# A change to a kernel

A Trainium2 kernel in raw Bass. Each change is traced through the code before it is run; then its result is given, and at the end why.

## The inputs

From the reference program:

~~~python
D_MODEL = 1024
BATCH = 1
SEQ = 1024
DEPTH = 1
DN_HEAD_DIM = 128
DN_WIDTH = D_MODEL // 2
DN_HEADS = DN_WIDTH // DN_HEAD_DIM
SHORT_CONV = 4
GLA_VAL_DIM = 128
GLA_WIDTH = D_MODEL - DN_WIDTH
GLA_HEADS = GLA_WIDTH // GLA_VAL_DIM
GLA_KEY_DIM = GLA_VAL_DIM // 2
GLA_GATE_RANK = 16
GLA_TAU = 16.0
MIX_WIDTH = DN_WIDTH + GLA_WIDTH
IN_SPLITS = (DN_WIDTH, DN_WIDTH, DN_WIDTH, DN_WIDTH, DN_HEADS, DN_HEADS,
             GLA_HEADS * GLA_KEY_DIM, GLA_HEADS * GLA_KEY_DIM, GLA_WIDTH, GLA_WIDTH, GLA_GATE_RANK)
IN_WIDTH = sum(IN_SPLITS)
CHUNK = 64
D_FF = 2816
FFN_CONV = 3
ALPHA = (2.0 * DEPTH) ** 0.25
BETA_INIT = (8.0 * DEPTH) ** -0.25
EPS = 1e-6
_first_inputs = first_inputs
_narrow_inputs = first_inputs
N_ATTN_HEADS = 8
HEAD_DIM = 64
ATTN_WIDTH = N_ATTN_HEADS * HEAD_DIM
N_RG_BLOCKS = 8
RG_WIDTH = 512
RG_BLOCK = RG_WIDTH // N_RG_BLOCKS
MIX_WIDTH_2 = ATTN_WIDTH + RG_WIDTH
IN_COLS = 3 * ATTN_WIDTH + 2 * RG_WIDTH
BAND_BLOCK = 64
CONV_WIDTH = 4
def setup_inputs(seed=0):
    out = dict(first_inputs(seed))
    for name, value in second_inputs(seed + 1).items():
        if name != "x":
            out[name + "_2"] = value
    return out
def setup_inputs(seed=0):
    import zlib
    import numpy as np
    out = dict(_drawn_inputs(seed))
    spreads = {}
    factors = {'norm_mix_g_2': 2.737,
     'conv_b_2': 3.43,
     'rg_a_b_2': 8.0,
     'rg_x_b_2': 8.0,
     'norm_cross_g_2': 8.0,
     'norm_mem_g_2': 8.0,
     'norm_mlp_g_2': 8.0}
    for name, (base, spread) in spreads.items():
        noise = np.random.default_rng([zlib.crc32(name.encode()), seed]).standard_normal(out[name].shape)
        drawn = base * np.exp(spread * noise) if base else spread * noise
        out[name] = __import__('jax').numpy.asarray(drawn.astype(out[name].dtype))
    for name, factor in factors.items():
        out[name] = (out[name] * factor).astype(out[name].dtype)
    return out
~~~

## The kernel

This version passes the check below. Parts that the changes do not touch are left out, as marked.

~~~python
import math
from contextlib import ExitStack
import concourse.bass as bass
from concourse import mybir
F32 = mybir.dt.float32
F32R = mybir.dt.float32r
I32 = mybir.dt.int32
ALU = mybir.AluOpType
ACT = mybir.ActivationFunctionType
AX = mybir.AxisListType.X
P = 128
BANK = 512
D = 1024
KD = D // P
T = 1024
NT = T // P
HALVES = T // BANK
EPS = 1e-6
ALPHA = 2.0 ** 0.25
H4 = 4
# ... lines 21 to 26 left out
NGC = T // GC
# ... lines 28 to 39 left out
SPLITS = 3
# ... lines 41 to 62 left out
    def at(self, name, *key):
        if self.known is None:
            return self.sem(name), 1
        return self.sem(name), self.known[(name, *key)]
# ... lines 67 to 97 left out
def half(h):
    return slice(h * BANK, (h + 1) * BANK)
# ... lines 100 to 110 left out
def projections(k, stage, w, c0, n_cols, split=False, scale=None):
    for c in range(n_cols // P):
        p = k.panel(stage, (c,), rows_of(w, 0, D, c0 + c * P, P), split, scale)
# ... lines 114 to 116 left out
def token_products(k, stage, w, c0, halves, n_k, n_tiles=NT, scale=None):
    for h in halves:
        for k0 in range(0, n_k, 2):
            rows = None if scale is None else (scale, h)
            p = k.panel(stage, (h, k0), rows_of(w, k0 * P, 2 * P, c0 + h * BANK, BANK), False, rows)
# ... lines 122 to 128 left out
def grouped_products(k, stage, w, n_k, between, groups=GROUPS, banks=GROUP_BANKS, resident=False, split=False, made=()):
    held, made = {}, list(made)
    for group, tiles in enumerate(groups):
        number = 0
        for k0 in range(0, n_k, 2):
            for h in range(HALVES):
                p = held.get((h, k0))
                if p is None:
                    p = made.pop(0) if made else \
                        k.panel(stage, (group, h, k0), rows_of(w, k0 * P, 2 * P, h * BANK, BANK), split)
# ... lines 139 to 149 left out
def in_turn(steps, lag):
    out, at = [], [-lag * n for n in range(len(steps))]
    while any(at[n] < len(s) for n, s in enumerate(steps)):
        for n, s in enumerate(steps):
# ... lines 154 to 159 left out
DELTA_BANKS = {"decay": ("g_row", "g_col"), "scores": ("kk", "kq", "vt", "kt"),
# ... lines 161 to 182 left out
def ada_steps(k, part, ring):
    steps = []
    for n in range(2):
        for k2 in range(KD // 2):
            def mult(n=n, k2=k2):
                p = k.panel("ada", (part, n, k2),
                            rows_of(k.dram["w_ada"][0], 2 * k2 * P, 2 * P, part * D + n * BANK, BANK), False)
# ... lines 190 to 199 left out
def piece_steps(k, stage, w, c0, c, ring, after=(), halves=range(HALVES)):
    steps, panel = [], []
    for h in halves:
        for q in range(4):
            def mult(h=h, q=q):
                if not panel:
                    panel.append(k.panel(stage, (c,), rows_of(w, 0, D, c0 + c * P, P), False))
# ... lines 207 to 220 left out
def schedule(k):
# ... lines 222 to 275 left out
    for m, steps in enumerate(dense):
# ... lines 277 to 288 left out
    for c, part in enumerate((GT_A, SH_F, SC_F, None)):
# ... lines 290 to 295 left out
    for m, (_, n, s) in enumerate(steps):
# ... lines 297 to 309 left out
    for c in range(4):
        p = k.panel("gg", (c, 1), rows_of(w_in, 0, D, O_GG + c * P, P), False)
# ... lines 312 to 335 left out
    def up_panel(c, g):
        return k.panel("up", (c, g), rows_of(w_up, 0, D, c * P + g * FF, P), True)
# ... lines 338 to 358 left out
    for i in range(NFF // 2):
# ... lines 360 to 368 left out
        ps = [k.panel("down", (i, h), rows_of(w_down, i * 2 * P, 2 * P, h * BANK, BANK), True, (1, h)) for h in range(2)]
# ... lines 370 to 390 left out
    def ck(c):
        p = k.panel("ck", (c,), rows_of(d["w_ck_2"][0], 0, D, c * P, P), False)
        k.banks.take(("ck", c), (0, 1))
        k.unit("ck", c, p, used=p, last=("ck", c))
    def cv(k0):
        p = k.panel("cv", (0, k0), rows_of(d["w_cv_2"][0], k0 * P, 2 * P, 0, BANK), False)
# ... lines 397 to 400 left out
    def rg_panels(i):
        return [k.panel("rg", (i, g), rows_of(w_in2, 0, D, i * P + 1536 + g * 512, P), True) for g in range(2)]
# ... lines 403 to 442 left out
    for i in range(4):
# ... lines 444 to 448 left out
        else:
            first = [k.panel("v", (0, k0), rows_of(w_in2, k0 * P, 2 * P, 1024, BANK), True) for k0 in range(0, KD, 2)]
# ... lines 451 to 505 left out
    made = [k.panel("w_out", (0, h, 0), rows_of(d["w_out_2"][0], 0, 2 * P, h * BANK, BANK), True) for h in range(2)]
# ... lines 507 to 531 left out
    ps = [k.panel("cq", (c,), rows_of(d["w_cq_2"][0], 0, D, c * P, P), True) for c in range(CROSS)]
# ... lines 533 to 570 left out
    def first_panels():
        first_in.extend(k.panel("mlp_in", (0, c), rows_of(w_mi, 0, D, c * P, P), True) for c in range(4))
# ... lines 573 to 587 left out
    for i in range(NFF2 // 4):
        ps = first_in if i == 0 else [k.panel("mlp_in", (i, c), rows_of(w_mi, 0, D, (i * 4 + c) * P, P), True)
# ... lines 590 to 600 left out
        for u in range(2):
            ps = [k.panel("mlp_out", (i, u, h), rows_of(w_mo, (i * 4 + u * 2) * P, 2 * P, h * BANK, BANK), True)
# ... lines 603 to 606 left out
    first, second, third = (0, 1, 2, 3), (4, 5), (6, 7)
# ... lines 608 to 612 left out
    for h in range(2):
        last_out(h, first)
    norm_start(k, "norm_final", first)
    last_out(0, second)
    finals((0, 1), first)
    last_out(1, second)
    finals((2,), first)
    for n in second:
        k.unit("squares", "norm_final", n)
    for h in range(2):
        last_out(h, third)
    for n in third:
        k.unit("squares", "norm_final", n)
    finals((3,), first)
    k.unit("deviation", "norm_final", 4, 8)
    finals((4, 5, 6, 7), second)
def norm_start(k, s, tiles):
    for n in tiles:
        k.unit("moments" if s in (0, 1, 2) else "squares", s, n)
    k.unit("deviation", s, tiles[0], tiles[-1] + 1)
def norm_apply(k, s, n, tiles):
    if s != 2:
        slots = (2, 3) if s == "norm_mem" else (0, 1, 2, 3)
        slot = slots[k.xhat_turn.get(s, 0) % len(slots)]
        k.xhat_turn[s] = k.xhat_turn.get(s, 0) + 1
        k.xhat_use[(s, n)] = slot, k.xhat_last.get(slot)
        k.xhat_last[slot] = s, n
    k.unit("norm_apply", s, n, tiles[0])
def norm_features(k, s, tiles, ring, chunks):
    for j in chunks:
        k.banks.take(("feat", s, tiles[0], j), ring)
    if tiles not in k.feat_groups.setdefault(s, []):
        k.feat_groups[s].append(tiles)
    k.unit("norm_features", s, tiles, chunks)
def memory(k, nc, stack):
    names = {}
    def place(name, shape, dt=F32, at=None):
        nonlocal top
        size = 4
        for n in shape[1:]:
            size *= n
        size = -(-size // 32) * 32
        if at is None:
            at, top = top, top + size
        names[name] = names.get(name, 0) + 1
        unique = name if names[name] == 1 else f"{name}_{names[name]}"
        assert at + size <= limit, (name, at, size)
        return nc.alloc_sbuf_tensor_at(unique, list(shape), dt, offset=at)
    top, limit = 20608, 229344
    k.ident, k.ones, k.upper = (place(n, [P, P]) for n in ("ident", "ones", "upper"))
    k.cols = place("cols", [P, k.n_vt * P])
    k.in_scale, k.in_bias = place("in_scale", [P, 2, KD]), place("in_bias", [P, 2, KD])
    k.eps_col, k.eps_q, k.one = place("eps_col", [P, 1]), place("eps_q", [P, 1]), place("one_col", [P, 1])
    k.quads = place("quads", [P, 1])
    k.stats, k.moments = place("stats", [P, 2, 2, 6]), place("moments", [P, NT + 2, 2])
    k.rstd, k.newton = place("rstd", [P, NT + 2]), place("newton", [P, 2, NT + 2])
    k.log_a = place("log_a", [P, NT, 2 * H4])
    k.cond, k.mod_col = place("cond", [P, KD]), place("mod_col", [P, 4, KD])
    k.w_rab, k.ab = place("w_rab", [P, KD, RANK + 8]), place("ab", [P, NT, 8])
    k.heads, k.ab_tmp = place("heads", [P, 2, 4]), place("ab_tmp", [P, NT, 8])
    k.taps, k.g_last = place("taps", [P, 12, 4]), place("g_last", [P, 2, 2, 2])
    k.ffn_taps = place("ffn_taps", [P, 2, NFF, 4])
    k.params, k.npar = place("params", [P, 4, 11]), place("npar", [P, 4, 2])
    k.lam, k.lam_sp = place("lam", [P, 8]), place("lam_sp", [P, 8])
    k.inv_freq = place("inv_freq", [P, 1])
    k.c_stat = place("c_row_stat", [P, C_AHEAD + 3, 4])
    first_panel = top
    k.panels = [place(f"panel{n}", [P, D]) for n in range(SLOTS)]
    rows = top
    k.norm_rows = place("norm_rows", [P, 2, D])
    late = top
    k.gate_row = place("gate_row", [P, 2, D])
    k.masks, k.chunk_mask = place("masks", [P, 7, P]), place("chunk_mask", [P, P])
    start = top
    k.ft, k.mixed = place("ft", [P, KD, T]), place("mixed", [P, 8, T])
    after_ft = start + 4 * KD * T
    k.v_feat, k.g_v = place("v_feat", [P, 4, T]), place("g_v", [P, NT, BANK])
    k.xhat0 = place("xhat_ln0", [P, NT, D], at=after_ft)
    k.x_in = place("x_in", [P, NT, D], at=after_ft + 4 * 8 * T)
    second = top
# ... lines 693 to 698 stand in the diff
    k.rab, k.keep, k.w_g2 = place("rab", [RANK + 8, T]), place("keep", [P, BANK]), place("w_g2", [RANK, 2 * P])
    k.st_g = place("st_g", [P, H4, P])
    k.k_inv, k.kd_tok = place("k_inv", [P, 4, P]), place("kd_tok", [P, 2, P])
    k.at_g, k.sq_g = place("at_g", [P, 4, P]), place("sq_g", [P, 4, P])
    k.kd, k.e_down, k.e_up = (place(n, [P, 2, P]) for n in ("k_dec", "e_down", "e_up"))
    top = second
    k.z = place("z", [P, 4, T])
    k.state = place("state", [P, H4, P], at=rows)
    k.mod_part = place("mod_part", [P, BANK], at=rows + 4 * BANK * 3)
    k.mod_first = [place(f"mod_first{n}", [P, BANK], at=late + 4 * BANK * n) for n in range(4)]
# ... lines 709 to 715 stand in the diff
        t.q = place(f"qd{u}", [P, H4, P])
        t.rhs, t.lt = place(f"rhs{u}", [P, H4, P]), place(f"lt{u}", [P, H4, P])
        t.ltm = t.vnew = place(f"ltm_vnew{u}", [P, H4, P])
# ... lines 719 to 724 stand in the diff
    k.cos_w, k.sin_w = place("cos_out", [P, BANK], at=early(2, 64)), place("sin_out", [P, BANK], at=early(2, 2048 + 64))
    k.masks_w = place("masks_out", [P, 5, WINDOW], at=early(3, 64))
    k.dist_i = place("dist_i", [P, 3, WINDOW], I32, at=early(4, 1024 + 64))
    k.dist, k.near = place("dist", [P, 3, WINDOW], at=early(5, 64)), place("near", [P, 3, WINDOW], at=early(6, 64))
    k.count, k.pos_i = place("count", [P, 2, WINDOW], at=early(6, 3072 + 64)), place("pos_i", [P, BANK], I32, at=early(7, 1024 + 64))
    k.resid = place("resid", [P, NT, D], at=limit - 4 * NT * D)
# ... lines 731 to 738 stand in the diff
    k.ft2 = [place(f"ft_{n}", [P, KD, T], F32R, at=at(b)) for n, b in (("hi", 0), ("lo", 12))]
    k.ffn_hid = [[place(f"ffn_hid{n}_{x}", [P, T], F32R, at=at(8 + 2 * n + m)) for m, x in enumerate(("hi", "lo"))]
                 for n in range(2)]
# ... lines 742 to 758 stand in the diff
    k.v_near = place("v_near", [P, NT, HEADS, HD + 1])
    k.v_class = place("v_class", [P, CLASSES, 2, HEADS, HD + 1])
    k.k_feat = place("k_feat", [P, PAIRS, T])
    k.near_masks = place("near_masks", [P, 5, WINDOW])
    k.resid2 = place("resid2", [P, NT, D], at=at(16))
    k.scores = [place(f"scores{n}", [P, BANK], at=at(n // 2, 2048 * (n % 2))) for n in range(2 * AHEAD + 2)]
    k.p_t = [place(f"p_t{n}", [P, 4, P], at=at(3 + n // 2, 2048 * (n % 2))) for n in range(4)]
    k.heads_out = [place(f"heads_out{n}", [P, 2, 4, 4, HD], at=x) for n, x in enumerate((at(5), rows))]
    k.row_stat = [place(f"row_stat{n}", [P, 2, 8, 2, 4], at=at(7, 512 * n)) for n in range(2)]
# ... lines 768 to 774 stand in the diff
    top = at(12)
    k.c_scores = [place(f"c_scores{n}", [P, MEM]) for n in range(C_AHEAD + 3)]
    k.p_tc = [place(f"p_tc{n}", [P, MEM // P, BANK]) for n in range(2)]
    k.ft3 = [place(f"ftm_{n}", [P, KD, T], F32R, at=at(b)) for n, b in (("hi", 0), ("lo", 30))]
    k.mlp_hid = [[place(f"mlp_hid{n}_{x}", [P, T], F32R, at=at((8, 10, 24, 26)[n] + m)) for m, x in enumerate(("hi", "lo"))]
                 for n in range(4)]
    k.high3 = [place(f"panelm_hi{n}", [P, D], F32R, at=at(12 + n)) for n in range(SPLITS)]
    k.mlp_act = [place(f"mlp_act{n}", [P, BANK], at=late + 4 * BANK * n) for n in range(2)]
    k.mlp_sq = [place(f"mlp_square{n}", [P, BANK], at=late + 4 * BANK * (2 + n)) for n in range(2)]
    k.bank = [stack.enter_context(nc.psum_tensor(f"bank{n}", [P, BANK], F32)) for n in range(8)]
class Shared(Kernel):
    def __init__(self, nc, dram, known, stack):
        self.nc, self.dram, self.stack = nc, dram, stack
        self.signals, self.banks = Signals(nc, stack, known), Banks()
        self.order, self.panel_list, self.split_list = [], [], []
        self.split_index, self.release, self.last_use, self.resident = {}, {}, {}, set()
        self.slot, self.slot_before, self.slot_user, self.ring_turn = [], [], {}, {}
        self.high_at, self.high_before = {}, {}
        self.feat_groups = {}
        self.xhat_turn, self.xhat_use, self.xhat_last = {}, {}, {}
        self.first_col, self.n_rows = {}, 0
        for name in VECTORS:
            self.first_col[name] = self.n_rows
            self.n_rows += dram[name].size() // P
        self.n_vt = -(-self.n_rows // P)
        self.loads = []
        for name in VECTORS:
            rows, at, n, done = flat_rows(dram[name]), self.first_col[name], dram[name].size() // P, 0
            while done < n:
                t, row = divmod(at + done, P)
                take = min(n - done, P - row)
                self.loads.append((t, row, take, rows[done:done + take, :]))
                done += take
        memory(self, nc, stack)
        schedule(self)
    def col(self, name, n=0, count=1):
        return self.cols[:, self.first_col[name] + n:self.first_col[name] + n + count]
    def panel(self, stage, key, src, split, scale=None):
        p = len(self.panel_list)
        slot = self.in_ring(tuple(range(4 if stage in WIDE else SLOTS)))
        self.slot.append(slot)
        self.slot_before.append(self.slot_user.get(slot))
        self.slot_user[slot] = p
        if split:
            self.split_index[p] = len(self.split_index)
            self.split_list.append(p)
            if stage in ("w_out", "cq"):
                high = self.in_ring((4, 5, "more 0", "more 1"))
            elif stage in WIDE:
                high = self.in_ring((4, 5))
            else:
                high = self.in_ring(tuple(f"{stage[:3] == 'mlp'} {n}" for n in range(SPLITS)))
            self.high_at[p], self.high_before[p] = high, self.slot_user.get(high)
            self.slot_user[high] = p
        self.panel_list.append((stage, src, split, scale))
        return p
    def in_ring(self, ring):
        n = self.ring_turn.get(ring, 0)
        self.ring_turn[ring] = n + 1
        return ring[n % len(ring)]
    def unit(self, name, *args, used=None, last=None):
        if used is not None:
            self.release[used] = last
            self.last_use[used] = len(self.order)
        self.order.append((name, args, used))
    def passed(self, p, index, high=False):
        before = self.high_before[p] if high else self.slot_before[p]
        return before is None or self.last_use[before] < index
    def released(self, lane, p):
        return ("panel_used", p) if self.release[p] is None else lane.filled(*self.release[p])
    def quadrants(self, part, n):
        if part in (SH_A, SC_A):
            return self.mod_first[n + 2 * (part == SC_A)], None
        if part == GT_F:
            return self.mod_last, (GT_F, 0) if n else None
        before = (part, 0) if n else {GT_A: None, SH_F: (GT_A, 1), SC_F: (SH_F, 1)}[part]
        return self.mod_part, before
    def view(self, p):
        _, src, _, _ = self.panel_list[p]
        return self.panels[self.slot[p]][:].rearrange("p (a b) -> p a b", a=src.shape[1])
    def halves_of(self, p):
        stage, src, _, _ = self.panel_list[p]
        if self.high_at[p] in (4, 5):
            high = self.low[self.high_at[p]]
        elif stage in ("w_out", "cq"):
            high = self.high_more[int(self.high_at[p].split()[1])]
        else:
            high = (self.high3 if stage.startswith("mlp") else self.high)[int(self.high_at[p].split()[1])]
        return [x[:].rearrange("p (a b) -> p a b", a=src.shape[1]) for x in (high, self.low[self.slot[p]])]
class Program(Lane):
# ... lines 865 to 892 left out
    def xhat_free(self, s, n):
# ... lines 894 to 898 left out
        return self.k.xhat[slot]
# ... lines 900 to 911 left out
    def run(self, steps):
        for index, (name, args, used) in enumerate(self.k.order):
# ... lines 914 to 918 left out
def tensor_program(k):
# ... lines 920 to 962 left out
    def norm_features(s, tiles, chunks):
        for j in chunks:
            ps = free("feat", s, tiles[0], j)
            for i, n in enumerate(tiles):
                pe.wait_ge("normed" if s in (0, 1) else "scaled", s, n)
                src = k.xhat0[:, n, :] if s == 0 else k.xhat[k.xhat_use[(s, n)][0]]
                m = te.transpose(ps[:, tile(i)], src[:, tile(j)], k.ident[:])
            fill(m, "feat", s, tiles[0], j)
    def wide(ps, lhs, rhs, start, stop):
        pairs = [(lhs[0], rhs[0])] + ([(lhs[0], rhs[1]), (lhs[1], rhs[0])] if len(lhs) > 1 else [])
        for j, (a, b) in enumerate(pairs):
# ... lines 974 to 1052 left out
    def per_head(key, lhs, rhs_of, width=P):
        ps = free(*key)
        for h in range(H4):
            m = te.matmul(ps[:, tile(h)], lhs(h), rhs_of(h), start=True, stop=True)
        fill(m, *key)
    def turned(key, src):
        ps = free(*key)
        for h in range(H4):
            m = te.transpose(ps[:, tile(h)], src(h), k.ident[:])
        fill(m, *key)
    def delta(n, s):
# ... lines 1064 to 1067 left out
        if s == "decay":
            pe.wait_ge("decay_dve", "log_a")
            per_head(("delta", n, "g_row"), lambda h: k.log_a[:, n, h:h + 1].broadcast_to([P, P]), lambda h: k.upper[:])
            ps = free("delta", n, "g_col")
            fill(te.matmul(ps[:, 0:H4], k.upper[:], k.log_a[:, n, 0:H4], start=True, stop=True), "delta", n, "g_col")
# ... lines 1073 to 1082 left out
        elif s.startswith("left"):
# ... lines 1084 to 1090 left out
            for h in range(H4):
                m = te.matmul(ps[:, h * GC:(h + 1) * GC], t.ltm[:, h, :], blocks(t.inv, lv, 0)[:, h], start=True, stop=True)
            fill(m, "delta", n, s)
        elif s.startswith("right"):
# ... lines 1095 to 1103 left out
            for h in range(H4):
# ... lines 1105 to 1111 left out
            if lv < 6:
                ps = free("delta", n, s, "x")
                for h in range(H4):
# ... lines 1115 to 1124 left out
        elif s == "out":
# ... lines 1126 to 1128 left out
            for h in range(H4):
# ... lines 1130 to 1236 left out
    def score(t):
# ... lines 1238 to 1242 left out
        if n == 0:
            near = [(T - HD, 0, HD), (0, HD, WINDOW - HD)]
# ... lines 1245 to 1248 left out
        for k0, c0, count in near:
            for hb, rows in enumerate(heads):
                te.matmul(banks[hb][:, c0:c0 + count], k.mix2[rows, pair, tile(n)],
                          k.k_feat[rows, pair, k0:k0 + count], start=True, stop=True)
        for hb, rows in enumerate(heads):
# ... lines 1254 to 1336 left out
def vector_program(k):
    dve = k.nc.vector
    v = Program(k, dve)
    ID4 = spread(k.ident[:], 1, H4)
# ... lines 1341 to 1357 left out
    v.before = before
# ... lines 1359 to 1416 left out
    def deviation(s, n0, n1):
# ... lines 1418 to 1428 left out
        did(dve.tensor_scalar(x, var, 1.0 if centred else 1.0 / D, EPS, ALU.mult, ALU.add), "var")
# ... lines 1430 to 1456 left out
    def norm_scale_rows(s, n):
        v.wait_ge("normed", s, n)
        v.wait_ge("rows_scaled", s)
        x = k.xhat[k.xhat_use[(s, n)][0]]
        dve.tensor_tensor(k.resid[:, n, :], x[:], k.norm_rows[:, 0, :], ALU.mult).then_inc(*v.new("rows_applied", s, n))
    def norm_features(s, tiles, chunks):
# ... lines 1463 to 1466 left out
        for j in chunks:
# ... lines 1468 to 1477 left out
            elif s == 1:
                x = k.feat_part[j % 2][:, 0:n]
# ... lines 1480 to 1491 left out
        for j in chunks:
            if s == 1 and j % 2 == 0:
                v.wait_ge("ft_hi", s, tiles[0], j)
                dve.tensor_tensor(k.ft2[1][:, j, cols], k.feat_part[0][:, 0:n], k.ft2[0][:, j, cols].bitcast(F32),
# ... lines 1496 to 1521 left out
    def piece_out(stage, c, h):
# ... lines 1523 to 1530 left out
        dve.tensor_scalar(out, pre[:, h * BANK:(h + 1) * BANK], k.taps[:, c, 0:1], None, ALU.mult).then_inc(
            *v.new("conv_tap", c, h, 0))
        for j in range(1, 4):
            v.wait_ge("conv_tap", c, h, j - 1)
            dve.scalar_tensor_tensor(out, pre[:, j + h * BANK:j + (h + 1) * BANK], k.taps[:, c, j:j + 1], out, ALU.mult,
# ... lines 1536 to 1608 left out
    def delta(n, s):
# ... lines 1610 to 1615 left out
        def heads(key):
            return v.bank(*key)[:].rearrange("p (h c) -> p h c", h=H4)
        if s == "decay":
            if n > 1:
                v.wait_ge(*v.evicted("delta", n - 2, "st"))
            v.wait_ge(*v.filled("delta", n, "g_col"))
            g_col = v.bank("delta", n, "g_col")[:, 0:H4]
            dve.tensor_copy(t.g_col[:, 4, :], g_col)
            evict(dve.tensor_tensor(t.g_col[:, 0, :], g_col, k.log_a[:, n, H4:2 * H4], ALU.subtract), "delta", n, "g_col")
        elif s == "rest":
            v.wait_ge(*v.evicted("delta", n, "g_row"))
            v.wait_ge(*v.evicted("delta", n, "g_col"))
            did(dve.tensor_tensor(t.decay[:], t.g_row[:], spread(t.g_col[:, 0, :], 2, P), ALU.subtract), "minus")
            did(dve.tensor_tensor(t.g_col[:, 2, :], t.g_row[:, :, P - 1], t.g_col[:, 0, :], ALU.subtract), "end")
            done("minus")
            did(dve.tensor_scalar(t.decay[:], t.decay[:], 0.0, None, ALU.min), "min")
        elif s == "scores":
            v.wait_ge("delta_act", n, "decay")
            did(dve.tensor_tensor(t.decay[:], t.decay[:], spread(k.upper[:], 1, H4), ALU.mult), "decay")
# ... lines 1635 to 1639 left out
            evict(dve.tensor_tensor(words(t.lt), v.bank("delta", n, "kk")[:], words(t.decay), ALU.mult),
                  "delta", n, "kk")
            v.wait_ge(*v.filled("delta", n, "kq"))
            evict(dve.tensor_tensor(words(t.at), v.bank("delta", n, "kq")[:], words(t.decay), ALU.mult),
                  "delta", n, "kq")
            v.wait_ge(*v.evicted("delta", n, "kk"))
            did(dve.tensor_tensor(t.ltm[:], t.lt[:], spread(k.masks[:, 0, :], 1, H4), ALU.mult), "ltm")
# ... lines 1647 to 1653 left out
            evict(dve.tensor_tensor(t.inv[:], ID4, heads(("delta", n, "lt")), ALU.subtract), "delta", n, "lt")
        elif s.startswith("right"):
            lv = int(s[5:])
            def half_bank(what):
                ps = v.bank("delta", n, s, what)[:, 0:H4 * GC]
                return ps.rearrange("p (h n c) -> p h n c", h=H4, c=1 << lv)
# ... lines 1660 to 1671 left out
            else:
                x = t.inv_t[0:GC, :, GC:P]
                ps = v.bank("delta", n, s, "xt")[0:GC, 0:H4 * GC].rearrange("p (h c) -> p h c", h=H4)
                evict(dve.tensor_tensor(x, x, ps, ALU.subtract), "delta", n, s, "xt")
            if lv == 6:
                v.wait_ge(*v.evicted("delta", n, "kt"))
                v.wait_ge("delta_act", n, "end")
                did(dve.tensor_tensor(t.ktok[:], t.ktok[:], spread(t.g_col[:, 2, :], 2, P), ALU.mult), "ktok")
        elif s == "carry":
# ... lines 1681 to 1683 left out
            evict(dve.tensor_tensor(t.rhs[:], heads(("delta", n, "ks")), spread(t.g_col[:, 1, :], 2, P), ALU.mult),
# ... lines 1685 to 1688 left out
        elif s == "out":
            v.wait_ge(*v.filled("delta", n, "o"))
            did(dve.tensor_tensor(k.state[:], k.state[:], spread(t.g_col[:, 3, :], 2, P), ALU.mult), "state")
            v.wait_ge(*v.filled("delta", n, "st"))
            done("state")
            evict(dve.tensor_tensor(words(k.state), words(k.state), v.bank("delta", n, "st")[:], ALU.add),
                  "delta", n, "st")
        elif s == "norm":
            v.wait_ge("delta_act", n, "rms")
            evict(dve.scalar_tensor_tensor(k.mixed[:, 0:4, tok], heads(("delta", n, "o")), k.col("dn_norm_g"), t.sq[:],
                                           ALU.mult, ALU.mult), "delta", n, "o")
# ... lines 1700 to 1776 left out
    def up(c, g, h, p):
# ... lines 1778 to 1785 left out
        dve.tensor_scalar(out, pre[:, 1 + h * BANK:1 + (h + 1) * BANK], w[:, 0:1], w[:, 3:4], ALU.mult,
                          ALU.add).then_inc(*v.new("ffn_tap", c, g, h, 0))
        for j in range(1, 3):
            v.wait_ge("ffn_tap", c, g, h, j - 1)
            dve.scalar_tensor_tensor(out, pre[:, 1 + j + h * BANK:1 + j + (h + 1) * BANK], w[:, j:j + 1], out,
# ... lines 1791 to 1803 left out
    def rg_params():
# ... lines 1805 to 1814 left out
        dve.memset(k.u_in[:, 0:2], 0.0)
        dve.memset(k.u_in[:, 2 + T:3 + T], 0.0).then_inc(*v.new("rg_dve", "params"))
    def rg_in(i, g, h, p):
# ... lines 1818 to 1828 left out
        dve.tensor_scalar(k.uc[:], k.u_in[:, 0:T], par[:, 0:1], par[:, 4:5], ALU.mult, ALU.add).then_inc(
            *v.new("rglru_dve", i, "tap", 0))
        for j in range(1, 4):
            v.wait_ge("rglru_dve", i, "tap", j - 1)
            dve.scalar_tensor_tensor(k.uc[:], k.u_in[:, j:j + T], par[:, j:j + 1], k.uc[:], ALU.mult,
# ... lines 1834 to 2029 left out
def scalar_program(k):
# ... lines 2031 to 2061 left out
    def before(index, used):
        if used is None or not k.panel_list[used][2]:
            return
        while split_turn[0] < len(splits) and split_turn[0] <= k.split_index[used] + (3 if k.panel_list[used][0] in ("w_out", "cq") else SPLITS - 1) and \
# ... lines 2066 to 2069 left out
    a.before = before
# ... lines 2071 to 2086 left out
    def norm_features(s, tiles, chunks):
# ... lines 2088 to 2091 left out
        for j in chunks:
# ... lines 2093 to 2095 left out
            if s == 1:
                a.wait_ge(*a.evicted(*key))
                act.activation(k.ft2[0][:, j, cols], k.feat_part[j % 2][:, 0:n], ACT.Copy).then_inc(*a.new("ft_hi", *key[1:]))
# ... lines 2099 to 2144 left out
        dst, before = k.quadrants(i, n)
# ... lines 2146 to 2153 left out
    def piece_out(stage, c, h):
        if stage == "qkv":
# ... lines 2156 to 2159 left out
            evict(act.copy(k.pre[c % 2][:, 3 + h * BANK:3 + (h + 1) * BANK], a.bank(stage, c, h)[:]), stage, c, h)
# ... lines 2161 to 2193 left out
    def delta(n, s):
# ... lines 2195 to 2202 left out
        elif s == "rest":
            a.wait_ge("delta_dve", n, "min")
            did(act.activation(t.decay[:], t.decay[:], ACT.Exp), "decay")
            act.activation(t.g_col[:, 1, :], t.g_col[:, 4, :], ACT.Exp)
            act.activation(t.g_col[:, 2, :], t.g_col[:, 2, :], ACT.Exp)
            did(act.activation(t.g_col[:, 3, :], t.g_row[:, :, P - 1], ACT.Exp), "end")
# ... lines 2209 to 2219 left out
        elif s.startswith("left"):
            a.wait_ge(*a.evicted("delta", n, "kq"))
            a.wait_ge(*a.filled("delta", n, s))
            ps = a.bank("delta", n, s)[:, 0:H4 * GC]
            evict(act.copy(blocks(t.prod, int(s[4:]), 0), ps.rearrange("p (h n c) -> p h n c", h=H4, c=1 << int(s[4:]))),
# ... lines 2225 to 2269 left out
    def up(c, g, h, p):
# ... lines 2271 to 2274 left out
        evict(act.activation(k.ffn_in[g][:, 3 + h * BANK:3 + (h + 1) * BANK], a.bank("up", c, g, h)[:], ACT.Copy),
# ... lines 2276 to 2288 left out
    def rg_in(i, g, h, p):
        a.wait_ge(*a.filled("rg", i, g, h))
        if g == 0:
# ... lines 2292 to 2294 left out
            evict(act.copy(k.u_in[:, 2 + h * BANK:2 + (h + 1) * BANK], a.bank("rg", i, g, h)[:]), "rg", i, g, h)
# ... lines 2296 to 2380 left out
def gpsimd_program(k):
# ... lines 2382 to 2396 left out
    def before(index, used):
        if used is None or used not in worked:
            return
        while turn[0] < len(worked) and turn[0] <= worked.index(used) + SPLITS - 1 and \
# ... lines 2401 to 2408 left out
    g.before = before
# ... lines 2410 to 2452 left out
    def norm_features(s, tiles, chunks):
# ... lines 2454 to 2456 left out
        for j in chunks:
            if j % 2:
                g.wait_ge("ft_hi", s, tiles[0], j)
                pool.tensor_tensor(k.ft2[1][:, j, cols], k.feat_part[1][:, 0:len(tiles) * P],
# ... lines 2461 to 2468 left out
    def delta(n, s):
        t = k.delta[n % 2]
        if s.startswith("left"):
# ... lines 2472 to 2477 left out
            pool.tensor_tensor(t.ltm[:], t.lt[:], spread(k.masks[:, lv, :], 1, H4), ALU.mult).then_inc(
# ... lines 2479 to 2532 left out
    def wrap():
        g.features_ready("norm_mix", NT)
        for x, w in zip(k.ft4, k.wrapped):
            pool.tensor_copy(w[:, :, 0:HD], x[:, :, T - HD:T])
# ... lines 2537 to 2552 left out
def sync_program(k):
# ... lines 2554 to 2569 left out
    sp.before = before
# ... lines 2571 to 2577 left out
    def norm_rows(s):
# ... lines 2579 to 2587 left out
        for n, name in enumerate(names):
# ... lines 2589 to 2591 left out
    def rab_load():
        w_in = d["w_in"][0]
        for n, (dst, src) in enumerate(((k.w_rab[:, :, 0:RANK], rows_of(w_in, 0, D, O_GR, RANK)),
                                        (k.w_rab[:, :, RANK:RANK + 8], rows_of(w_in, 0, D, O_A, 8)),
# ... lines 2596 to 2611 left out
    def gate_rows():
        for n, part in enumerate((GT_A, GT_F)):
            sync.dma_start(k.gate_row[:, n, :], d["b_ada"][0, part * D:(part + 1) * D].partition_broadcast(P)).then_inc(
# ... lines 2615 to 2617 left out
    def gates():
        sp.wait_ge("gates_zero")
        n = 0
        for ty, w in enumerate((d["rg_a_w_2"][0], d["rg_x_w_2"][0])):
# ... lines 2622 to 2717 left out
def kernel(**inputs):
# ... lines 2719 to 2723 left out
    def declare(nc):
        dram = {name[3:]: nc.dram_tensor(name, a.shape, mybir.dt.from_np(a.dtype), kind="ExternalInput").ap()
                for name, a in arrays.items()}
        dram["out"] = nc.dram_tensor("out", (1, T, D), F32, kind="ExternalOutput").ap()
        dram["mask_spill"] = nc.dram_tensor("mask_spill", (P, 5 * WINDOW), F32, kind="Internal").ap()
        dram["stat_spill"] = nc.dram_tensor("stat_spill", (2, 2, BANK, 8), F32, kind="Internal").ap()
        dram["angle_spill"] = nc.dram_tensor("angle_spill", (P, T), F32, kind="Internal").ap()
        dram["spill"] = nc.dram_tensor("spill", (T, D), F32, kind="Internal").ap()
# ... lines 2732 to 2740 left out
~~~

## The check

Each version is built for the chip and then run in the instruction-level simulator with its race detector on. The run must end, and the outputs must be finite and agree with the reference within bounds. A version can fail by a data race, a semaphore race, a deadlock, NaN or inf, wrong values, a read of memory that it has not written, or a refusal by the build. The simulator fills memory that was never written with NaN and refuses most reads of bytes that still belong to an earlier tile.

## Change 1, to the kernel above

~~~diff
--- before.py
+++ after.py
@@ -693,6 +693,7 @@
     k.vec_rows = place("vec_rows", [P, k.n_vt, P])
     top = second
     k.pre = [place(f"conv_in{n}", [P, 3 + T]) for n in range(2)]
+    top = second + 8 * D + 256
     k.g_qk, k.cum = place("g_qk", [P, 4, T]), place("cum", [P, 2, T])
     k.length = place("length", [P, T], at=top)
     k.cum_tmp = place("cum_tmp", [P, 2, BANK])
@@ -709,7 +710,6 @@
     k.delta = []
     for u in range(2):
         t = Kernel()
-        t.g_col = place(f"g_col{u}", [P, 5, H4])
         t.g_row = t.ktok = place(f"g_row_ktok{u}", [P, H4, P])
         t.inv_t = place(f"inv_t{u}", [P, H4, P])
         t.decay = t.prod = place(f"decay_prod{u}", [P, H4, P])
@@ -719,6 +719,8 @@
         t.at, t.vtok = place(f"at{u}", [P, H4, P]), place(f"vtok{u}", [P, H4, P], at=rows + 4 * BANK * (1 + u))
         t.sq = t.inv = place(f"sq_inv{u}", [P, H4, P])
         k.delta.append(t)
+    for u, t in enumerate(k.delta):
+        t.g_col = place(f"g_col{u}", [P, 5, H4])
     def early(blocks, more):
         return second + 4 * D * blocks + more
     k.ang, k.turns = place("ang", [P, BANK], at=early(0, 2048)), place("turns", [P, BANK], at=early(1, 0))
@@ -731,8 +733,8 @@
     whole, limit = limit, limit - 4 * NT * D
     def at(blocks, more=0):
         return start + 4 * D * blocks + more
-    k.xhat = [place(f"xhat{n}", [P, D], at=at(25 + n, 192)) for n in range(4)]
-    k.feat_part = [place(f"feat_part{n}", [P, BANK], at=at(29, 192 + 4 * BANK * n)) for n in range(2)]
+    k.xhat = [place(f"xhat{n}", [P, D], at=at(25 + n, 256)) for n in range(4)]
+    k.feat_part = [place(f"feat_part{n}", [P, BANK], at=at(29, 256 + 4 * BANK * n)) for n in range(2)]
     k.square = place("square", [P, D], at=late + 8 * D)
     k.gated = place("gated", [P, BANK], at=late + 8 * D)
     k.mod_last = place("mod_last", [P, BANK], at=late + 8 * D + 4 * BANK)
@@ -742,17 +744,17 @@
     k.ffn_conv = [place(f"ffn_conv{n}", [P, T], at=at(20 + n)) for n in range(2)]
     k.ffn_in = [place(f"ffn_in{n}", [P, 3 + T], at=at(22 + n, 32 * n)) for n in range(2)]
     k.low = [place(f"panel_lo{n}", [P, D], F32R, at=first_panel + 4 * D * n) for n in range(SLOTS)]
-    k.high = [place(f"panel_hi{n}", [P, D], F32R, at=at(24 + n, 96)) for n in range(SPLITS)]
+    k.high = [place(f"panel_hi{n}", [P, D], F32R, at=at(24 + n, 256)) for n in range(SPLITS)]
     limit = whole
     k.ft4 = [k.ft2[0], place("ftx_lo", [P, KD, T], F32R, at=at(16))]
     k.mix2 = place("mix2", [P, 8, T], at=at(8))
     k.gates_w = place("gates_w", [P, 4, 4, P], at=rows)
     top = at(24)
-    k.u_in = place("u_in", [P, 3 + T])
     k.uc, k.h_f = place("uc", [P, T]), place("h_fwd", [P, T])
     k.ra = [place(f"gate_a{z}", [P, T]) for z in range(2)]
     k.ri, k.th, k.a_ = ([place(f"{n}{z}", [P, T]) for z in range(2)] for n in ("gate_x", "th", "a_coef"))
     k.wrapped = [place(f"wrapped_{x}", [P, KD, P], F32R) for x in ("hi", "lo")]
+    k.u_in = place("u_in", [P, 3 + T])
     k.cos, k.sin = place("cos", [P, T], at=rows), place("sin", [P, T], at=rows + 4 * T)
     k.t_cos, k.t_sin = (place(n, [P, BANK], at=late + 8 * D + 4 * BANK * j) for j, n in enumerate(("t_cos", "t_sin")))
     top = at(24)
@@ -768,7 +770,7 @@
     k.least, k.weight = place("least", [P, 8, 4], at=at(7, 1024)), place("weight", [P, 8, 4], at=at(7, 1152))
     k.factor, k.part = place("factor", [P, 2, 8, 4], at=at(7, 1280)), place("part", [P, 2, 8, 4], at=at(7, 1536))
     k.mix_hi, k.mix_lo = place("mix_hi", [P, 8, T], F32R, at=at(30, 512)), place("mix_lo", [P, 8, T], F32R, at=at(8))
-    k.high_more = [place(f"panel_more{n}", [P, D], F32R, at=x) for n, x in enumerate((at(24), at(29, 192)))]
+    k.high_more = [place(f"panel_more{n}", [P, D], F32R, at=x) for n, x in enumerate((at(24), at(29, 256)))]
     k.ft5, k.c_q = [k.ft2[0], k.mix_lo], place("c_q", [P, CROSS, T], at=at(30, 512))
     k.k_mem, k.v_mem = place("k_mem", [P, CROSS, MEM], at=late), place("v_mem", [P, MEM // P, BANK], at=late + 4 * D)
     k.mem_t, k.mem_ft = place("mem_t", [P, MEM // P, D], at=at(20)), place("mem_ft", [P, KD, MEM], at=at(22))
~~~

### Trace

1. The hunks, in order.
 - Hunk 1: `top = second + 8 * D + 256` after `k.pre`, so `g_qk`, `cum`, `length`, `cum_tmp` and the GLA tiles after them move.
 - Hunks 2 and 3: `t.g_col` goes from the head of each delta set to behind both sets.
 - Hunk 4: `xhat` and `feat_part` go from +192 to +256.
 - Hunk 5: `high` goes from +96 to +256, and `u_in` goes from the front of the RG block to behind `wrapped`.
 - Hunk 6: the second `high_more` goes from +192 to +256.
 - No semaphore, PSUM bank, shape or instruction changes.

2. Hunk 1 in bytes. One `pre` is 1027·4 = 4108, padded to 4128, so two end at second+8256. The old `g_qk` was 8256..24640; the new one is 8448..24832, a shift of 192. `cum` becomes 24832..33024.
 `near` starts at `early(6, 64)` = 24640, so `g_qk[:, 3, 976:1024]` now covers the first 192 bytes of `near`, which `cum` covered before.
 Is `near` dead by then? `masks_w` at 12352 starts exactly at old `g_qk[1]`, so that range already had to wait for the masks. The waits themselves are left out, so this stays a small open risk.

3. GLA tail after the shift: `length` and `cum_tmp` share 33024..37120, `rab` ends at 41216, `keep` 43264, `w_g2` 44288, `st_g` 46336, `k_inv` 48384, `kd_tok` 49408, `at_g` 51456, `sq_g` 53504, and the last tile, `e_up`, ends at 56576. `place` asserts the limit; resid's end, derived in step 5, is at least second+57856, so the tail fits.

4. Hunks 2 and 3. `z` takes second..16384. Each delta set has nine 2048-byte tiles, 18432 bytes, so the sets end at 34816 and 53248. `g_col0` is 53248..53344 and `g_col1` 53344..53440; the total end is unchanged.
 The old `g_col0` lay over `g_qk`; the new ones lie over `sq_g[:, 3, 64:112]`. The first write is `dve.tensor_copy(t.g_col[:, 4, :], g_col)` after `v.wait_ge(*v.filled("delta", n, "g_col"))`, and that fill waits on `"decay_dve", "log_a"`. Neither line names the last GLA use of `sq_g`.
 If the last GLA norm is known complete to VectorE, by a wait or an explicit drain, before delta step 0, it closes; the lines between are left out, so it remains a possibility.
 Reuse two chunks later still has `v.wait_ge(*v.evicted("delta", n - 2, "st"))`, which holds for g_col 0 and 1 at n = 2, 4 and 7 alike.

5. Hunk 4. `feat_part` ends at at(30, 256). Its limit is 229344 − 32768 = 196576. `mix_hi`, at(30, 512) plus 32768, passes the assert against 229344, so at(30, 512) ≤ 196576 and `feat_part` fits below `resid`.
 `resid` therefore begins at or after at(30, 512).

6. Hunk 5, `high`. `ffn_in1` ends at at(24, 64), below at(24, 256). `high1` now coincides with `xhat0` and `high2` with `xhat1`; before, `high2` touched both. No new pair of buffers meets here, so this closes.

7. Hunk 5, `u_in`. Old place: at(24)..at(25, 32), just below the `xhat` start at(25, 192) and far below `resid`. New order: `uc` 24, `h_f` 25, `ra` 26 and 27, `gate_x` 28 and 29, `th` 30 and 31, `a_coef` 32 and 33, `wrapped` 34 and 35, `u_in` 36..(37, 32).
 Summing from 20608 with six panels and four vector tiles puts start near 73.0 KB and `resid` near at(30, 736)..at(38, 736). The panel and vector counts are inferred, but the `mix_hi` bound supports the place: `u_in` lies inside `resid`, around token tiles 5 and 6.

8. Who writes `u_in` first? `rg_params` does: `dve.memset(k.u_in[:, 0:2], 0.0)` and `dve.memset(k.u_in[:, 2 + T:3 + T], 0.0)`. These need no product, unlike `act.copy(k.u_in[...])`, which waits on `a.filled("rg", i, g, h)` and so follows the features.
 `wrap` shows the contrast: it writes former `resid` bytes only after `g.features_ready("norm_mix", NT)`. The printed memsets carry no such wait; lines 1805 to 1814 are left out. At the old address they had to follow `high0`, not `resid`.
 `norm_scale_rows` writes `k.resid`, and a DRAM `spill` of shape (T, D) exists. A memset issued during the norm may meet accesses of `resid` on other queues, with no ordering seen in the print. The Trainium skill's architecture page says engines run in parallel and order only through semaphores.

9. Hunk 6. `high_more[1]` becomes at(29, 256)..(30, 256), below `mix_hi` at (30, 512) and starting where `xhat3` ends. This closes.

10. Weighing. Space and alignment close. Three overlays pair buffers anew: `g_qk` on `near`, `g_col` on `sq_g`, and the pads of `u_in` on `resid`. The last is the most exposed, since its first write needs no data from the preceding phase. Its position is not printed, so the failure is likely rather than proven; a memset unordered with `resid` traffic would be reported as a data race before any value is compared.

Verdict before the run: it fails with a data race (chance of passing: 42 in 100).

### Result

The version read memory that it had not written, or went out of bounds.

~~~text
RuntimeError: Attempt to read data for sbuf tensor resid_152 (id: 109) accessed memory that's potentially conflicting with
  - u_in_196 (line 660, 
~~~

## Trying a fix

Steps 7 and 8 found this. The message has a read of `resid_152` (id 109) meeting `u_in_196` (line 660, then cut). Moving `u_in` behind `wrapped` likely put it inside `resid`. A repair must return it to at(24), below `resid`, where its early memsets were already ordered.

~~~diff
--- before.py
+++ after.py
@@ -751,9 +751,9 @@
     k.gates_w = place("gates_w", [P, 4, 4, P], at=rows)
     top = at(24)
+    k.u_in = place("u_in", [P, 3 + T])
     k.uc, k.h_f = place("uc", [P, T]), place("h_fwd", [P, T])
     k.ra = [place(f"gate_a{z}", [P, T]) for z in range(2)]
     k.ri, k.th, k.a_ = ([place(f"{n}{z}", [P, T]) for z in range(2)] for n in ("gate_x", "th", "a_coef"))
     k.wrapped = [place(f"wrapped_{x}", [P, KD, P], F32R) for x in ("hi", "lo")]
-    k.u_in = place("u_in", [P, 3 + T])
     k.cos, k.sin = place("cos", [P, T], at=rows), place("sin", [P, T], at=rows + 4 * T)
     k.t_cos, k.t_sin = (place(n, [P, BANK], at=late + 8 * D + 4 * BANK * j) for j, n in enumerate(("t_cos", "t_sin")))
~~~

`u_in` again spans at(24) to at(25, 32), below `resid` and below `xhat0` at at(25, 256), so its memsets meet only `high0`, as before the change. The other RG tiles return to their passing addresses, and the shifted `high`, `xhat` and `feat_part` give them no new neighbour. The total is unchanged. `g_col` on `sq_g` and `g_qk` on `near` remain risks, though the run passed those phases without a read error. Chance of passing: 83 in 100.

The patched version passed the check.

The pass confirms the cure: `u_in` no longer lies in `resid`. No chip ran it. It gives up hunk 5's move, so the RG tiles again start 32 bytes past a block. "its memsets meet only `high0`" is false: the memset of `k.u_in[:, 0:2]` lies below `high0`, on the tail of `ffn_in1`, as before the change. That these memsets were ordered was inferred from the pass, their waits being left out. "A repair must return it to at(24)" is stricter than the rule: another place whose earlier tile is dead by then would also serve.

## Why change 1 failed

The rule is the check's: most reads of bytes that belong to another tile are refused.

`resid` is placed at `limit - 4 * NT * D`, so it covers bytes 196576 to 229344. The printed placements alone put `start` at 67200 or above, and the assert on `mix_hi` holds it to 73184 or below. At at(36), `u_in` starts between 214656 and 220640 and ends by 224768, wholly inside `resid`.

The likely writer stays `rg_params`, whose memsets need no product. Before the change `u_in` was clear of `resid`, and the last RG tile there was `wrapped`, which ended at at(37, 32) and whose copies come after `g.features_ready("norm_mix", NT)`.

If a chip ran those memsets before the read, the read would take zeros in those words. That was not run.

The trace in hindsight. Steps 7 and 8 found the right pair and the likely writer. Step 10 went wrong in turning that into "a memset unordered with `resid` traffic would be reported as a data race before any value is compared". It assumed that nothing orders the memsets with the accesses of `resid`; here VectorE's own waits on `rows_applied` stand between the memsets and its next reads of those tiles. The check also says that the simulator "refuses most reads of bytes that still belong to an earlier tile", and a refused read is what the run gave.

Step 7 also called the place inferred. It could be proved: `self.low[self.high_at[p]]` with indices 4 and 5 needs at least six panels, and the six panels, three square tiles, two row tiles and the masks already give `start` at least 67200, where anything above 44992 is enough for the overlap. A chance of 42 was therefore too high. Step 8's "At the old address they had to follow `high0`" does not hold for the memset of `k.u_in[:, 0:2]`, which lay below `high0` on the tail of `ffn_in1`.

The overlays of `g_qk` on `near` and of `g_col` on `sq_g` remain in the patched version, which passed, so neither failed there.

Step 6's "No new pair of buffers meets here" and step 10's count of three new overlays were wrong. With `u_in` gone from the front, `uc` started at at(24) on the tail of `ffn_in1`, which ends at at(24, 64), and `high1`, up to at(26, 256), reached `ra[0]` at at(26). The message, as far as it is printed, reports neither pair, and the patched version has neither. The count also missed `sq_inv1`: hunks 1 to 3 bring its start from second+51392 to second+51200 and the end of `at_g` from second+51264 to second+51456, so the two now share 256 bytes. That overlay stays in the patched version, which passed.

To carry over. When a tile moves to another fixed offset, compute which live tile lies beneath it and check its earliest write, initialising memsets included, against the last read of that tile. Where such a write can precede the read, expect the check's refusal of the read as well as a race.
